# A change to a kernel

A Trainium2 kernel in Tile. Each change is traced through the code before it is run; then its result is given, and at the end why.

## The inputs

From the reference program:

~~~python
D_MODEL = 1024
BATCH = 1
SEQ = 256
DEPTH = 2
RMS_EPS = 1e-6
D_FF = 2816
SSD_WIDTH = D_MODEL
SSD_HEADDIM = 64
SSD_HEADS = SSD_WIDTH // SSD_HEADDIM
SSD_GROUPS = 2
SSD_HPG = SSD_HEADS // SSD_GROUPS
SSD_STATE = 128
SSD_CONV = 5
SSD_CHUNK = 128
SSD_XBC = SSD_WIDTH + 2 * SSD_GROUPS * SSD_STATE
MLA_HEADS = 8
MLA_Q_LORA = D_MODEL // 4
MLA_KV_LORA = D_MODEL // 8
MLA_NOPE = 64
MLA_ROPE = 32
MLA_QK = MLA_NOPE + MLA_ROPE
MLA_V = 64
MLA_WIDTH = MLA_HEADS * MLA_V
ROPE_BASE = 10000.0
ATTN_BLOCK = 128
CONV_WIDTH = D_MODEL // 2
CONV_GROUPS = 8
CONV_K = 3
D_MIX = SSD_WIDTH + MLA_WIDTH + CONV_WIDTH
IN_SIZES = (SSD_WIDTH, SSD_XBC, 2 * SSD_HEADS, MLA_Q_LORA, MLA_KV_LORA, MLA_ROPE, CONV_WIDTH, CONV_WIDTH, CONV_WIDTH)
D_IN = SSD_WIDTH + SSD_XBC + 2 * SSD_HEADS + MLA_Q_LORA + MLA_KV_LORA + MLA_ROPE + 3 * CONV_WIDTH
kernel_name = 'hybrid_ssd_mla_conv_macaron_encoder'
~~~

The reference program's inputs, by name, type and shape:

~~~text
x: float32 [1, 256, 1024]
positions: int32 [1, 256]
ffn1_norm: float32 [2, 1024]
ffn1_w_gate: float32 [2, 1024, 2816]
ffn1_w_up: float32 [2, 1024, 2816]
ffn1_w_down: float32 [2, 2816, 1024]
mix_norm: float32 [2, 1024]
w_in: float32 [2, 1024, 4544]
ssd_conv_w: float32 [2, 5, 1536]
ssd_conv_b: float32 [2, 1536]
ssd_dt_bias: float32 [2, 2, 16]
ssd_a_log: float32 [2, 2, 16]
ssd_d: float32 [2, 16]
ssd_norm: float32 [2, 1024]
mla_q_norm: float32 [2, 256]
mla_w_uq: float32 [2, 256, 768]
mla_kv_norm: float32 [2, 128]
mla_w_ukv: float32 [2, 128, 1024]
mla_q_head_norm: float32 [2, 96]
mla_k_head_norm: float32 [2, 96]
mla_out_norm: float32 [2, 512]
conv_w: float32 [2, 3, 512]
conv_out_norm: float32 [2, 512]
w_out: float32 [2, 2048, 1024]
ffn2_norm: float32 [2, 1024]
ffn2_w_gate: float32 [2, 1024, 2816]
ffn2_w_up: float32 [2, 1024, 2816]
ffn2_w_down: float32 [2, 2816, 1024]
~~~

## The kernel

This version passes the check below. Parts that the changes do not touch are left out, as marked.

~~~python
import math
from contextlib import ExitStack
import concourse.bass as bass
import concourse.tile as tile
from concourse import mybir
from concourse._compat import with_exitstack
from concourse.masks import make_identity
F32 = mybir.dt.float32
F32R = mybir.dt.float32r
I32 = mybir.dt.int32
AF = mybir.ActivationFunctionType
ALU = mybir.AluOpType
AX = mybir.AxisListType
PSUM = bass.MemoryType.PSUM
P = 128
D = 1024
S = 256
NT = S // P
KT = D // P
# ... lines 20 to 24 left out
NH = 8
QK = 96
HALF = 16
OFF_Z, OFF_XBC, OFF_DT = 0, 1024, 2560
OFF_CH, OFF_CB, OFF_CC = 3008, 3520, 4032
# ... lines 30 to 34 left out
KC = -0.703952253
KA, KB, KK = 10.0 / (3.0 * KC ** 2), 5.0 / KC ** 4, 0.375 * KC ** 5
@with_exitstack
def trunk(ctx: ExitStack, tc: tile.TileContext, I: dict, out: bass.AP):
    nc = tc.nc
    V, A, T, G = nc.vector, nc.scalar, nc.tensor, nc.gpsimd
    const = ctx.enter_context(tc.tile_pool(name="const", bufs=1))
    par = ctx.enter_context(tc.tile_pool(name="par", bufs=1))
# ... lines 43 to 48 left out
    ykp = ctx.enter_context(tc.tile_pool(name="yk", bufs=4))
    b4p = ctx.enter_context(tc.tile_pool(name="b4", bufs=6))
    mixp = ctx.enter_context(tc.tile_pool(name="mix", bufs=1))
    sm = ctx.enter_context(tc.tile_pool(name="sm", bufs=8))
    psp = ctx.enter_context(tc.tile_pool(name="ps", bufs=8, space=PSUM))
    uid = [0]
    def nm(s):
        uid[0] += 1
        return f"{s}{uid[0]}"
    def bank():
        return psp.tile([P, 512], F32, tag="ps", name=nm("ps"))
    def t2():
        return t2k.tile([P, 512], F32, tag="t2", name=nm("t2"))
    def t2r():
        return t2k.tile([P, 512], F32R, tag="t2", name=nm("t2r"))
    def t1():
        return t1k.tile([P, S], F32, tag="t1", name=nm("t1"))
    def small(n, dt=F32):
        if n <= 8:
            return sm.tile([P, 8], dt, tag="s8", name=nm("sm"), bufs=48)[:, :n]
        return sm.tile([P, 64], dt, tag="s64", name=nm("sm"))[:, :n]
    x = res.tile([P, NT, D], F32, name="x")
    for t in range(NT):
        for c in range(2):
            cs = slice(c * 512, (c + 1) * 512)
            nc.sync.dma_start(out=x[:, t, cs], in_=I["x"][0, t * P:(t + 1) * P, cs])
    ident = const.tile([P, P], F32, name="ident")
    make_identity(nc, ident)
    def tri(name, op, mult):
        t = const.tile([P, P], F32, name=name)
        G.memset(t, 1.0)
        G.affine_select(out=t, in_=t, compare_op=op, fill=0.0, base=0,
# ... lines 81 to 87 left out
    neg = const.tile([P, 2, P], BF16, name="neg")
    sel = const.tile([P, 32], BF16, name="sel")
    inv = const.tile([P, HALF], F32, name="inv")
    def derived_constants():
        V.tensor_copy(identb, ident)
        for d, m in enumerate((UI, LI)):
            V.tensor_scalar(out=neg[:, d, :], in0=m, scalar1=-1.0, scalar2=1e30, op0=ALU.add, op1=ALU.mult)
        s2 = small(32)
        V.tensor_tensor(out=s2, in0=ident[:, 0:32], in1=ident[:, 32:64], op=ALU.add)
# ... lines 97 to 104 stand in the diff
            m = src.shape[0]
            dma.dma_start(out=rows[n:n + m, :], in_=src)
# ... lines 107 to 115 stand in the diff
    def chunks(a):
        return a.rearrange("(c p) -> c p", p=P)
    def load_params(l, dma):
        prm = params[l]
        pt, at = columns(l, "pt", dma, (
            ("cw", I["ssd_conv_w"][l].rearrange("k (c p) -> (k c) p", p=P)), ("cb", chunks(I["ssd_conv_b"][l])),
            ("mx", chunks(I["mix_norm"][l])), ("f2", chunks(I["ffn2_norm"][l])),
# ... lines 123 to 133 stand in the diff
            dma.dma_start(out=br[:, o:o + m], in_=src.partition_broadcast(P))
            prm[key] = br[:, o:o + m]
            o += m
        V.tensor_scalar(out=prm["gq"], in0=prm["gq"], scalar1=KK * float(QK) ** -0.5, scalar2=None, op0=ALU.mult)
        V.tensor_scalar(out=prm["gk"], in0=prm["gk"], scalar1=KK, scalar2=None, op0=ALU.mult)
    params = [{}, {}]
    columns(0, "f1", nc.scalar, [("f1", chunks(I["ffn1_norm"][0]))], params[0])
    specs = []
    def cols(w, l, c0, n):
        return w[l, :, c0:c0 + n].rearrange("(k p) f -> p k f", p=P)
    def add(ap, shape, units):
        specs.append((ap, shape, units))
    two = [(slice(None), slice(0, P)), (slice(None), slice(P, 256))]
    kk = [(slice(0, 4), slice(None)), (slice(4, 8), slice(None))]
    rr = [(slice(0, 1), slice(None)), (slice(1, 2), slice(None))]
    def rows2(ap):
        add(ap.rearrange("(k p) f -> p k f", p=P), (2, D), rr)
    def spec_ffn(l, n):
        wg, wu, wd = I[f"{n}_w_gate"], I[f"{n}_w_up"], I[f"{n}_w_down"]
        def gu(j):
            add(cols(wg, l, j * 256, 256), (KT, 256), kk if j == 0 else two)
            add(cols(wu, l, j * 256, 256), (KT, 256), kk if j == 0 else two)
        nj = FF // 256
        for j in range(nj):
            gu(j)
            if j > 0:
                rows2(wd[l, (j - 1) * 256:j * 256, :])
        rows2(wd[l, FF - 256:FF, :])
    def spec_mix(l):
        w = I["w_in"]
        for q in range(2):
            add(w[l, q * 512:(q + 1) * 512, OFF_DT:OFF_DT + TQ].rearrange("(k p) f -> p k f", p=P),
                (4, TQ), [(slice(0, 2), slice(None)), (slice(2, 4), slice(None))])
        for c in (4, 5):
            add(cols(w, l, OFF_XBC + c * 256, 256), (KT, 256), two)
# ... lines 169 to 179 stand in the diff
            rows2(I["w_out"][l, c * 256:(c + 1) * 256, :])
    for l in range(DEPTH):
        spec_ffn(l, "ffn1")
# ... lines 183 to 189 stand in the diff
        r = rawp.tile([P, 2048], F32, tag="raw", name=nm("raw"))
        v = r[:, :a * b].rearrange("p (a b) -> p a b", b=b)
        nc.sync.dma_start(out=v, in_=ap)
        raws[c] = v
    def issue_split(i):
        c, u = flat[i]
        while st["dma"] <= min(c + AHEAD_DMA, len(specs) - 1):
            issue_dma(st["dma"])
            st["dma"] += 1
        sa, sb = specs[c][2][u]
        src = raws[c][:, sa, sb]
# ... lines 201 to 208 stand in the diff
            issue_split(st["unit"])
            st["unit"] += 1
    def next_unit():
        prefetch(1 + AHEAD_SPLIT)
        i = st["use"]
        st["use"] += 1
        return units.pop(i)
    def rsqrt_guess(m, n):
        i1 = small(n, I32)
        y = small(n)
        V.tensor_scalar(out=i1, in0=m.bitcast(I32), scalar1=1, scalar2=None,
                        op0=ALU.logical_shift_right)
        V.tensor_scalar(out=y.bitcast(I32), in0=i1, scalar1=-1.0, scalar2=float(0x5F1FFFF9),
                        op0=ALU.mult, op1=ALU.add)
        u = mul_sq(y, m, n)
        y1 = small(n)
        V.scalar_tensor_tensor(out=y1, in0=u, scalar=2.38924456, in1=y, op0=ALU.subtract, op1=ALU.mult)
        return y1
    def mul_sq(y, m, n):
        u = small(n)
        if n == 1:
            V.scalar_tensor_tensor(out=u, in0=y, scalar=m, in1=y, op0=ALU.mult, op1=ALU.mult)
        else:
            t = small(n)
# ... lines 233 to 235 left out
    def rsqrt(m, n):
        y = rsqrt_guess(m, n)
        u = mul_sq(y, m, n)
        w, r = small(n), small(n)
        V.scalar_tensor_tensor(out=w, in0=u, scalar=-KA, in1=u, op0=ALU.add, op1=ALU.mult)
        V.scalar_tensor_tensor(out=r, in0=w, scalar=KB, in1=y, op0=ALU.add, op1=ALU.mult)
        return r
    def mean_rsqrt(ss, n, width):
        m = small(n)
        V.tensor_scalar(out=m, in0=ss, scalar1=1.0 / width, scalar2=EPS, op0=ALU.mult, op1=ALU.add)
        return rsqrt(m, n)
    def split_evac(hi, lo, ps):
        A.activation(out=hi, in_=ps, func=AF.Copy)
        V.tensor_tensor(out=lo, in0=ps, in1=hi.bitcast(F32), op=ALU.subtract)
    def split_scaled(hi, lo, ps, g):
        A.activation(out=hi, in_=ps, func=AF.Copy, scale=g)
        V.scalar_tensor_tensor(out=lo, in0=ps, scalar=g, in1=hi.bitcast(F32), op0=ALU.mult, op1=ALU.subtract)
    def mm3(o, sh, sl, mh, ml, start, stop):
        T.matmul(o, sh, mh, start=start, stop=False)
        T.matmul(o, sh, ml, start=False, stop=False)
        T.matmul(o, sl, mh, start=False, stop=stop)
    def tsl(t):
        return slice(t * P, (t + 1) * P)
    def new_h():
        return res.tile([P, KT, 2, S], F32R, tag="h", name=nm("h"))
    def norm_scale(t):
# ... lines 262 to 274 stand in the diff
        for kt in range(KT):
            T.matmul(ps[kt // 4][:, tsl(kt % 4)], x[:, t, tsl(kt)], dg, start=True, stop=True)
        for kt in range(KT):
            split_scaled(h[:, kt, 0, tsl(t)], h[:, kt, 1, tsl(t)], ps[kt // 4][:, tsl(kt % 4)], gain(kt))
    class Norm:
        def __init__(self, gain):
            self.gain, self.dg, self.h = gain, {}, None
# ... lines 282 to 291 stand in the diff
        wh, wl = w
        for c in range(2):
            cs = slice(c * 512, (c + 1) * 512)
            T.matmul(acc[t][c], yh[:, tsl(t)], wh[:, 0, cs], start=first, stop=False)
            T.matmul(acc[t][c], yh[:, tsl(t)], wl[:, 0, cs], start=False, stop=False)
        for c in range(2):
            cs = slice(c * 512, (c + 1) * 512)
            T.matmul(acc[t][c], yl[:, tsl(t)], wh[:, 0, cs], start=False, stop=last)
    def residual(acc, t, scale):
        for c in range(2):
# ... lines 302 to 332 stand in the diff
            first.append(a)
        def turn():
            pT = bank()
            for j in range(2):
                for t in range(NT):
                    T.transpose(pT[:, j * S + t * P:j * S + (t + 1) * P], first[t][:, tsl(j)], ident)
            for j in range(2):
                act_split(pT[:, j * S:(j + 1) * S])
        acc = None
        for jj in range(1, nj):
            if jj in beside:
                beside[jj]()
            p = {}
            for which in range(2):
                for s in range(2):
                    wh, wl = next_unit()
                    p[which, s] = bank()[:, :S]
                    for kt in range(KT):
                        mm3(p[which, s], wh[:, kt, :], wl[:, kt, :], h[:, kt, 0, :], h[:, kt, 1, :],
                            kt == 0, kt == KT - 1)
# ... lines 353 to 355 left out
                a = t1()
                gate_up(p[0, s], p[1, s], a)
                act_split(a)
            if jj == 1:
                acc = acc_tiles()
            if jj < nj - 1:
                for j in (jj * 2 - 2, jj * 2 - 1):
                    w = next_unit()
# ... lines 364 to 372 stand in the diff
            T.matmul(pd, h[:, kt, 1, tsl(t)], wh, start=False, stop=kt == KT - 1)
    cos = const.tile([P, NT, HALF], F32, name="cos")
    sin = const.tile([P, NT, HALF], F32, name="sin")
    def rope_tables():
        posi = const.tile([P, NT], I32, name="posi")
        nc.gpsimd.dma_start(out=posi, in_=I["positions"].rearrange("b (t p) -> p (b t)", p=P))
        pos = const.tile([P, NT], F32, name="pos")
        V.tensor_copy(pos, posi)
        c1, c2 = 6.28125, 0.0019350051879882812
        c3 = 2 * math.pi - c1 - c2
        for t in range(NT):
            ang = small(HALF)
            V.tensor_scalar(out=ang, in0=inv, scalar1=pos[:, t:t + 1], scalar2=None, op0=ALU.mult)
            for dst, turn, shift in ((sin, 0.0, 0.0), (cos, 0.25, math.pi / 2)):
                k0, k = small(HALF), small(HALF)
# ... lines 388 to 390 left out
                V.tensor_scalar(out=k, in0=k0, scalar1=MAGIC, scalar2=None, op0=ALU.subtract)
                r = ang
                for cc in (c1, c2, c3):
                    r1 = small(HALF)
                    V.scalar_tensor_tensor(out=r1, in0=k, scalar=-cc, in1=r, op0=ALU.mult, op1=ALU.add)
                    r = r1
                r2, r3 = small(HALF), small(HALF)
                V.tensor_scalar(out=r2, in0=r, scalar1=shift, scalar2=3.1415925, op0=ALU.add, op1=ALU.min)
                V.tensor_scalar(out=r3, in0=r2, scalar1=-3.1415925, scalar2=None, op0=ALU.max)
                A.activation(out=dst[:, t, :], in_=r3, func=AF.Sin)
    def transpose_split(srcs, dst, gain):
        for q in range(2):
            ps = bank()
            for k in range(2):
                for t in range(NT):
                    c = (q * 2 + k) * P
                    T.transpose(ps[:, k * S + t * P:k * S + (t + 1) * P], srcs[t][:, c:c + P], ident)
            for k in range(2):
                split_scaled(dst[:, q * 2 + k, 0, :], dst[:, q * 2 + k, 1, :], ps[:, k * S:(k + 1) * S], gain(q * 2 + k))
    def new_yT():
        return ykp.tile([P, 4, 2, S], F32R, tag="yk", name=nm("yT"))
    def v3(a):
        return a.rearrange("p (t c) -> p t c", t=NT)
    def g3(a):
# ... lines 415 to 430 stand in the diff
        latT = []
        ssl = small(4)
        ms = small(4)
        for t in range(NT):
            for k, (a, b) in enumerate(((32, 288), (288, 416))):
                sq = t1()[:, :b - a]
                A.activation(out=sq, in_=tq[t][:, a:b], func=AF.Square, accum_out=ssl[:, t * 2 + k:t * 2 + k + 1])
                V.tensor_scalar(out=ms[:, t * 2 + k:t * 2 + k + 1], in0=ssl[:, t * 2 + k:t * 2 + k + 1],
                                scalar1=1.0 / (b - a), scalar2=EPS, op0=ALU.mult, op1=ALU.add)
        rl = rsqrt(ms, 4)
        qln, kln = t2(), t1()
        for t in range(NT):
            V.tensor_scalar(out=qln[:, t * S:(t + 1) * S], in0=tq[t][:, 32:288], scalar1=rl[:, t * 2:t * 2 + 1],
                            scalar2=KK, op0=ALU.mult, op1=ALU.mult)
            V.tensor_scalar(out=kln[:, tsl(t)], in0=tq[t][:, 288:416], scalar1=rl[:, t * 2 + 1:t * 2 + 2],
                            scalar2=KK, op0=ALU.mult, op1=ALU.mult)
        ea = small(64)[:, :32]
        A.activation(out=ea, in_=prm["al"], func=AF.Exp)
        V.tensor_scalar(out=ea[:, 0:16], in0=ea[:, 0:16], scalar1=-1.0, scalar2=None, op0=ALU.mult)
        xr = small(64)
        for t in range(NT):
            V.tensor_tensor(out=xr[:, t * 32:t * 32 + 32], in0=tq[t][:, 0:32], in1=prm["dtb"], op=ALU.add)
        ax, e, dd, rc, s_, z_ = (small(64) for _ in range(6))
        V.scalar_tensor_tensor(out=ax, in0=xr, scalar=-1.0, in1=xr, op0=ALU.mult, op1=ALU.max)
        A.activation(out=e, in_=ax, func=AF.Exp, scale=-1.0)
        V.tensor_scalar(out=dd, in0=e, scalar1=2.0, scalar2=None, op0=ALU.add)
        V.reciprocal(out=rc, in_=dd)
        V.tensor_tensor(out=s_, in0=e, in1=rc, op=ALU.mult)
        V.tensor_tensor(out=z_, in0=s_, in1=s_, op=ALU.mult)
        q_ = small(64)
        V.tensor_scalar(out=q_, in0=z_, scalar1=1.0 / 17, scalar2=None, op0=ALU.mult)
        for k in range(7, 0, -1):
            q1 = small(64)
            V.scalar_tensor_tensor(out=q1, in0=q_, scalar=1.0 / (2 * k + 1), in1=z_, op0=ALU.add, op1=ALU.mult)
            q_ = q1
        lg, mx = small(64), small(64)
        V.scalar_tensor_tensor(out=lg, in0=q_, scalar=1.0, in1=s_, op0=ALU.add, op1=ALU.mult)
        V.tensor_scalar(out=mx, in0=xr, scalar1=0.0, scalar2=None, op0=ALU.max)
        dt = mixp.tile([P, NT, 32], F32, tag="dt", name=nm("dt"))
        V.scalar_tensor_tensor(out=dt, in0=v3(lg), scalar=2.0, in1=v3(mx), op0=ALU.mult, op1=ALU.add)
        dA = mixp.tile([P, NT, 32], F32, tag="dA", name=nm("dA"))
        V.tensor_tensor(out=dA, in0=dt, in1=ea.unsqueeze(1).to_broadcast([P, NT, 32]), op=ALU.mult)
        chan, S_ = {}, {}
        def xbc_unit(ct):
            wh, wl = next_unit()
            ps = bank()[:, :S]
            for kt in range(KT):
                mm3(ps, wh[:, kt, :], wl[:, kt, :], h[:, kt, 0, :], h[:, kt, 1, :], kt == 0, kt == KT - 1)
            ac = t1()
            A.activation(out=ac, in_=ps, func=AF.Identity, scale=col("cw", 24 + ct), bias=col("cb", ct))
            for k in (0, 1, 3, 4):
                sh = k - 2
                o0, o1 = max(0, -sh), S - max(0, sh)
                V.scalar_tensor_tensor(out=ac[:, o0:o1], in0=ps[:, o0 + sh:o1 + sh], scalar=col("cw", k * 12 + ct),
                                       in1=ac[:, o0:o1], op0=ALU.mult, op1=ALU.add)
            th = t1()
            A.activation(out=th, in_=ac, func=AF.Tanh)
            V.scalar_tensor_tensor(out=th, in0=th, scalar=1.0, in1=ac, op0=ALU.add, op1=ALU.mult)
            chan[ct] = th
        def decays():
            psd = bank()
            T.matmul(psd[:, 0:16], SL, dA[:, 0, 0:16], start=True, stop=True)
            T.matmul(psd[:, 16:32], UI, dA[:, 1, 0:16], start=True, stop=True)
            T.matmul(psd[:, 32:48], SU, dA[:, 1, 16:32], start=True, stop=True)
            T.matmul(psd[:, 48:64], LI, dA[:, 0, 16:32], start=True, stop=True)
# ... lines 496 to 510 left out
            V.tensor_copy(F3[:, :, 64:96], v3(r2))
        def f3_transpose():
            ps = psp.tile([P, 1024], BF16, tag="ps", name=nm("psb"))
            for t in range(NT):
                T.transpose(ps[:96, tsl(t)], S_["F3"][:, t, :], identb)
            F3T = mixp.tile([96, S], BF16, tag="F3T", name=nm("F3T"))
            A.activation(out=F3T, in_=ps[:96, :S], func=AF.Copy)
            S_["F3T"] = F3T
        def latents():
            for c in range(3):
                ps = bank()[:, :S]
                for t in range(NT):
                    src = qln[:, t * S + c * P:t * S + (c + 1) * P] if c < 2 else kln[:, tsl(t)]
                    T.transpose(ps[:, tsl(t)], src, ident)
                r = t2r()
                split_scaled(r[:, :S], r[:, S:], ps, col("qn", c))
                latT.append((r[:, :S], r[:, S:]))
        def cb_products():
            psc, psb = bank(), bank()
            for g in range(2):
                for t in range(NT):
                    q = (g * 2 + t) * P
                    T.matmul(psc[:, q:q + P], chan[8 + g][:, tsl(t)], chan[10 + g][:, tsl(t)], start=True, stop=True)
                    T.transpose(psb[:, q:q + P], chan[8 + g][:, tsl(t)], ident)
            S_["cb"], S_["Bn"] = t2(), t2()
            A.activation(out=S_["cb"], in_=psc, func=AF.Copy)
            A.activation(out=S_["Bn"], in_=psb, func=AF.Copy)
        def x_tokens(g):
            for t in range(NT):
                if g == 0:
                    S_["xs", t] = b4p.tile([P, D], F32, tag="b4", name=nm("xs"))
                ps = bank()
                for k in range(4):
                    T.transpose(ps[:, tsl(k)], chan[g * 4 + k][:, tsl(t)], ident)
                A.activation(out=S_["xs", t][:, g * 512:(g + 1) * 512], in_=ps, func=AF.Copy)
        qk, vv = {}, []
        def mla_project():
            uq = [next_unit(), next_unit()]
            ukv = next_unit()
            ssq = small(32)
            for t in range(NT):
                qt = b4p.tile([P, D], F32, tag="b4", name=nm("q"))[:, :768]
                for c in range(2):
                    ps = bank()[:, :384]
                    cs = slice(c * 384, (c + 1) * 384)
                    for k in range(2):
                        mm3(ps, latT[k][0][:, tsl(t)], latT[k][1][:, tsl(t)], uq[k][0][:, 0, cs], uq[k][1][:, 0, cs],
                            k == 0, k == 1)
                    A.activation(out=qt[:, cs], in_=ps, func=AF.Copy)
                kt_ = b4p.tile([P, D], F32, tag="b4", name=nm("k"))[:, :768]
                k3 = kt_.rearrange("p (h f) -> p h f", h=NH)
                v = t2().rearrange("p (h f) -> p h f", h=NH)
                for c in range(2):
                    ps = bank()
                    cs = slice(c * 512, (c + 1) * 512)
                    mm3(ps, latT[2][0][:, tsl(t)], latT[2][1][:, tsl(t)], ukv[0][:, 0, cs], ukv[1][:, 0, cs], True, True)
                    p4 = ps.rearrange("p (h f) -> p h f", h=4)
                    A.activation(out=k3[:, c * 4:c * 4 + 4, 0:64], in_=p4[:, :, 0:64], func=AF.Copy)
                    A.activation(out=v[:, c * 4:c * 4 + 4, :], in_=p4[:, :, 64:128], func=AF.Copy)
                V.tensor_copy(k3[:, :, 64:96], tq[t][:, 416:448].unsqueeze(1).to_broadcast([P, NH, 32]))
                vv.append(v)
                qk["q", t], qk["k", t] = qt, kt_
                for i, tt in enumerate((qt, kt_)):
                    for c in range(2):
                        sq = t2()[:, :384]
                        A.activation(out=sq, in_=tt[:, c * 384:(c + 1) * 384], func=AF.Square)
                        o = (t * 2 + i) * 8 + c * 4
                        V.tensor_reduce(out=ssq[:, o:o + 4], in_=sq.rearrange("p (h f) -> p h f", h=4), axis=AX.X, op=ALU.add)
# ... lines 579 to 602 stand in the diff
            tt = qkT[key] = ykp.tile([P, 4, 512], F32, tag="yk", name=nm("qkT"))
            for hp in range(4):
                ps = bank()
# ... lines 606 to 612 stand in the diff
                S_["sums"] = mixp.tile([P, NT, NH], F32, tag="sums", name=nm("sums"))
            qT, kT = qkT["q"][:, hh // 2], qkT["k"][:, hh // 2]
            o = (hh % 2) * S
# ... lines 616 to 627 stand in the diff
                T.transpose(ps[:, tsl(q)], pr_[hh][:, tsl(q)], ident)
            pr_[hh] = t2()
            A.activation(out=pr_[hh], in_=ps, func=AF.Copy)
        def mla_values(hh):
            if hh == 0:
                S_["po"] = [bank() for _ in range(NT)]
            for t in range(NT):
                for kt in range(NT):
                    T.matmul(S_["po"][t][:, hh * 64:(hh + 1) * 64], pr_[hh][:, tsl(t * 2 + kt)],
                             vv[kt][:, hh, :], start=kt == 0, stop=kt == NT - 1)
            del pr_[hh]
        yT = {}
        def mla_out():
            rsum, ss = small(16), small(16)
            V.reciprocal(out=rsum, in_=S_["sums"].rearrange("p t h -> p (t h)"))
            for t in range(NT):
                sq = t2()
                A.activation(out=sq, in_=S_["po"][t], func=AF.Square)
                V.tensor_reduce(out=ss[:, t * 8:t * 8 + 8], in_=g3(sq), axis=AX.X, op=ALU.add)
            m1, m2, m3 = small(16), small(16), small(16)
            V.tensor_tensor(out=m1, in0=ss, in1=rsum, op=ALU.mult)
            V.tensor_tensor(out=m2, in0=m1, in1=rsum, op=ALU.mult)
            rs = mean_rsqrt(m2, 16, 64)
            V.tensor_tensor(out=m3, in0=rs, in1=rsum, op=ALU.mult)
            on = [t2() for _ in range(NT)]
# ... lines 653 to 655 left out
        def mla_end():
            yT["mla"] = new_yT()
            transpose_split(S_["on"], yT["mla"], lambda k: col("mn", k))
        un = {}
        def conv_unit(key, ct):
            wh, wl = next_unit()
            ps = bank()[:, :S]
            for kt in range(KT):
                mm3(ps, wh[:, kt, :], wl[:, kt, :], h[:, kt, 0, :], h[:, kt, 1, :], kt == 0, kt == KT - 1)
            if key == "cc":
                un[ct] = t1()
                A.activation(out=un[ct], in_=ps, func=AF.Copy)
            elif key == "ch":
                pr, ac = t1(), t1()
                V.tensor_tensor(out=pr, in0=ps, in1=un[ct], op=ALU.mult)
                A.activation(out=ac, in_=pr, func=AF.Copy, scale=col("w3", 4 + ct))
                V.scalar_tensor_tensor(out=ac[:, 1:], in0=pr[:, :S - 1], scalar=col("w3", ct), in1=ac[:, 1:],
                                       op0=ALU.mult, op1=ALU.add)
                V.scalar_tensor_tensor(out=ac[:, :S - 1], in0=pr[:, 1:], scalar=col("w3", 8 + ct), in1=ac[:, :S - 1],
                                       op0=ALU.mult, op1=ALU.add)
                un[ct] = ac
            else:
                V.tensor_tensor(out=un[ct], in0=ps, in1=un[ct], op=ALU.mult)
        def conv_out():
            ps, ss = [bank() for _ in range(NT)], small(16)
            for t in range(NT):
                for k in range(4):
                    T.transpose(ps[t][:, tsl(k)], un[k][:, tsl(t)], ident)
                sq = t2()
                A.activation(out=sq, in_=ps[t], func=AF.Square)
                V.tensor_reduce(out=ss[:, t * 8:t * 8 + 8], in_=g3(sq), axis=AX.X, op=ALU.add)
            rs = mean_rsqrt(ss, 16, 64)
            yn = [t2() for _ in range(NT)]
            for t in range(NT):
                V.tensor_tensor(out=g3(yn[t]), in0=g3(ps[t]), in1=hb(rs[:, t * 8:t * 8 + 8]), op=ALU.mult)
            S_["yn"] = yn
        def conv_end():
# ... lines 693 to 695 left out
        def ssd_states(t):
# ... lines 697 to 704 left out
        def ssd_states2(t):
# ... lines 706 to 712 left out
        def ssd_states3(t):
# ... lines 714 to 734 left out
        def ssd_decay(hh):
            g = hh // 8
            if hh % 8 == 0:
                ssd_begin(g)
            pf = bank()
            for d in range(2):
                c = d * 16 + hh
                T.matmul(pf[:, d * S:(d + 1) * S], identb, neg[:, d, :].unsqueeze(1).to_broadcast([P, NT, P]),
                         start=True, stop=False)
                T.matmul(pf[:, d * S:(d + 1) * S], sel[:96, c:c + 1].to_broadcast([96, P]), S_["F3T"], start=False, stop=True)
            E = t2()
            for d in range(2):
                for t in range(NT):
                    q = tsl(d * 2 + t)
                    A.activation(out=E[:, q], in_=pf[:, q], func=AF.Exp, bias=S_["nF"][:, t, d * 16 + hh:d * 16 + hh + 1])
            M = t2()
            V.tensor_tensor(out=M.rearrange("p (d q) -> p d q", d=2), in0=E.rearrange("p (d q) -> p d q", d=2),
                            in1=S_["cb"][:, g * S:(g + 1) * S].unsqueeze(1).to_broadcast([P, 2, S]), op=ALU.mult)
            Ms[hh] = M
        def ssd_head(hh):
            g, i = hh // 8, hh % 8
            if i == 0:
                S_["py", g] = [bank() for _ in range(NT)]
            M = Ms.pop(hh)
            hs = slice(i * 64, (i + 1) * 64)
            for t in range(NT):
                for d in range(2):
                    T.matmul(S_["py", g][t][:, hs], M[:, tsl(d * 2 + t)], S_["xd", g][t, d][:, hs], start=d == 0, stop=d == 1)
        sz = []
        def z_unit(c, t):
            if t == 0:
                S_["z"] = [next_unit(), next_unit()]
            if c == 0:
                sz.append(b4p.tile([P, D], F32, tag="b4", name=nm("sz")))
            un = S_["z"]
            ps = bank()[:, :S]
            tokens_mm(ps, h, t, lambda kt: (un[kt // 4][0][:, kt % 4, :], un[kt // 4][1][:, kt % 4, :]))
            th = t1()
            A.activation(out=th, in_=ps, func=AF.Tanh, scale=0.5)
            V.scalar_tensor_tensor(out=sz[t][:, c * S:(c + 1) * S], in0=th, scalar=1.0, in1=ps, op0=ALU.add, op1=ALU.mult)
        def ssd_end(g):
            gs = slice(g * 512, (g + 1) * 512)
            src = []
            for t in range(NT):
                o = o1[t][:, gs]
                V.tensor_tensor(out=o, in0=o, in1=S_["py", g][t], op=ALU.add)
                V.scalar_tensor_tensor(out=o, in0=o, scalar=0.5, in1=sz[t][:, gs], op0=ALU.mult, op1=ALU.mult)
                sq, ss = t2(), small(1)
                A.activation(out=sq, in_=o, func=AF.Square, accum_out=ss)
                rs = mean_rsqrt(ss, 1, 512)
                V.tensor_scalar(out=o, in0=o, scalar1=rs, scalar2=KK, op0=ALU.mult, op1=ALU.mult)
                src.append(o)
            S_["src", g] = src
        def ssd_turn(g):
            yT["ssd", g] = new_yT()
            transpose_split(S_["src", g], yT["ssd", g], lambda k: col("sn", g * 4 + k))
        acc = []
        def out_unit(key, k):
            if not acc:
                acc.extend(acc_tiles())
# ... lines 795 to 845 stand in the diff
    def setup1():
        columns(1, "f1", nc.gpsimd, [("f1", chunks(I["ffn1_norm"][1]))], params[1])
        load_params(1, nc.gpsimd)
    order = ctx.enter_context(tc.manual_schedule(engines={mybir.EngineType.PE}))
    norm = Norm(lambda k: params[0]["f1"](k))
    for t in range(NT):
# ... lines 852 to 868 stand in the diff
        'mla_out_norm', 'conv_w', 'conv_out_norm', 'w_out',
        'ffn2_norm', 'ffn2_w_gate', 'ffn2_w_up', 'ffn2_w_down']
def kernel(**inputs):
    import numpy as _np
    import concourse.bacc as _bacc
    from concourse.bass_utils import run_bass_kernel_spmd as _run
    nc = _bacc.Bacc("TRN2", target_bir_lowering=False, num_devices=1)
    arrays, aps = {}, {}
    for name in _INS:
# ... lines 878 to 885 left out
~~~

## The check

Each version is built for the chip and then run in the instruction-level simulator with its race detector on. The run must end, and the outputs must be finite and agree with the reference within bounds. A version can fail by a data race, a semaphore race, a deadlock, NaN or inf, wrong values, a read of memory that it has not written, or a refusal by the build. The simulator fills memory that was never written with NaN and refuses most reads of bytes that still belong to an earlier tile. Tile gives a tile its slot at its first write; tiles of one tag take their slots in the order in which the code first writes them, while other ready work may be reordered; a deadlock over slots is found when the kernel is built.

## Change 1, to the kernel above

~~~diff
--- before.py
+++ after.py
@@ -97,8 +97,8 @@
         V.tensor_tensor(out=sel, in0=s2, in1=ident[:, 64:96], op=ALU.add)
         for i in range(HALF):
             G.memset(inv[:, i:i + 1], float(10000.0 ** (-i / HALF)))
-    def columns(l, name, dma, srcs, prm):
-        rows = t2()[:, :P]
+    def columns(l, name, dma, srcs, prm, width=P):
+        rows = t2()[:, :width]
         n = 0
         at = {}
         for key, src in srcs:
@@ -107,9 +107,9 @@
             at[key] = n
             n += m
         ps = bank()
-        T.transpose(ps[:, :n], rows[:n, :], ident[:n, :n])
-        pt = par.tile([P, n], F32, name=f"{name}{l}")
-        V.tensor_copy(pt, ps[:, :n])
+        T.transpose(ps[:width, :n], rows[:n, :], ident[:n, :n])
+        pt = par.tile([width, n], F32, name=f"{name}{l}")
+        V.tensor_copy(pt, ps[:width, :n])
         for key, n0 in at.items():
             prm[key] = lambda i=0, n0=n0: pt[:, n0 + i:n0 + i + 1]
         return pt, at
@@ -123,11 +123,15 @@
             ("qn", chunks(I["mla_q_norm"][l])), ("kvn", chunks(I["mla_kv_norm"][l])),
             ("w3", I["conv_w"][l].rearrange("k (c p) -> (k c) p", p=P)), ("sn", chunks(I["ssd_norm"][l])),
             ("mn", chunks(I["mla_out_norm"][l])), ("cn", chunks(I["conv_out_norm"][l]))), prm)
+        hd, _ = columns(l, "hd", dma, (("cgq", I["mla_q_head_norm"][l:l + 1]), ("cgk", I["mla_k_head_norm"][l:l + 1])), prm, QK)
+        V.tensor_scalar(out=hd[:64, 0:1], in0=hd[:64, 0:1], scalar1=KK * float(QK) ** -0.5, scalar2=None, op0=ALU.mult)
+        V.tensor_scalar(out=hd[:64, 1:2], in0=hd[:64, 1:2], scalar1=KK, scalar2=None, op0=ALU.mult)
+        G.memset(hd[64:QK, :], 1.0)
         for n0, n1, c in ((at["cw"], at["cw"] + 72, 0.5), (at["mn"], at["mn"] + 8, KK)):
             V.tensor_scalar(out=pt[:, n0:n1], in0=pt[:, n0:n1], scalar1=c, scalar2=None, op0=ALU.mult)
-        br = par.tile([P, 272], F32, name=f"br{l}")
+        br = par.tile([P, 144], F32, name=f"br{l}")
         o = 0
-        for key, src in (("gq", I["mla_q_head_norm"][l]), ("gk", I["mla_k_head_norm"][l]),
+        for key, src in (("gq", I["mla_q_head_norm"][l, 64:QK]), ("gk", I["mla_k_head_norm"][l, 64:QK]),
                          ("dtb", I["ssd_dt_bias"][l].rearrange("a b -> (a b)")),
                          ("al", I["ssd_a_log"][l].rearrange("a b -> (a b)")), ("d", I["ssd_d"][l])):
             m = src.shape[0]
@@ -169,11 +173,11 @@
         add(I["mla_w_uq"][l].rearrange("(k p) f -> p k f", p=P), (2, 768), rr)
         add(I["mla_w_ukv"][l].rearrange("(k p) f -> p k f", p=P), (1, 1024),
             [(slice(0, 1), slice(None))])
-        for c in (0, 1, 2, 3):
-            add(cols(w, l, OFF_XBC + c * 256, 256), (KT, 256), two)
-        for q in range(2):
-            for off in (OFF_CC, OFF_CH, OFF_CB):
-                add(cols(w, l, off + q * 256, 256), (KT, 256), two)
+        for i in range(6):
+            if i < 4:
+                add(cols(w, l, OFF_XBC + i * 256, 256), (KT, 256), two)
+            off = (OFF_CC, OFF_CH, OFF_CB)[i % 3] + i // 3 * 256
+            add(cols(w, l, off, 256), (KT, 256), two)
         for c in range(4):
             add(cols(w, l, OFF_Z + c * 256, 256), (KT, 256), kk)
         for c in (6, 7, 4, 5, 0, 1, 2, 3):
@@ -183,7 +187,7 @@
         spec_mix(l)
         spec_ffn(l, "ffn2")
     raws, units = {}, {}
-    st = {"dma": 0, "unit": 0, "use": 0}
+    st = {"dma": 0, "unit": 0, "use": 0, "pool": lambda i: False, "gate_act": None, "gate_dve": None}
     flat = [(c, u) for c, s in enumerate(specs) for u in range(len(s[2]))]
     def issue_dma(c):
         ap, (a, b), _ = specs[c]
@@ -201,8 +205,14 @@
         _, a, b = src.shape
         hi = whi.tile([P, 1024], F32R, tag="whi", name=nm("whi"))[:, :a * b].rearrange("p (a b) -> p a b", b=b)
         lo = wlo.tile([P, 1024], F32R, tag="wlo", name=nm("wlo"))[:, :a * b].rearrange("p (a b) -> p a b", b=b)
-        A.activation(out=hi, in_=src, func=AF.Copy)
-        V.tensor_tensor(out=lo, in0=src, in1=hi.bitcast(F32), op=ALU.subtract)
+        i_hi = A.activation(out=hi, in_=src, func=AF.Copy)
+        E = G if st["pool"](i) else V
+        i_lo = E.tensor_tensor(out=lo, in0=src, in1=hi.bitcast(F32), op=ALU.subtract)
+        for ins, gate in ((i_hi, st["gate_act"]), (i_lo, st["gate_dve"])):
+            if gate is not None and ins.ins.engine == gate.ins.engine:
+                tc.add_manual_dep(ins.ins, gate.ins.name,
+                                  mybir.DependencyInfo(mybir.DependencyClass.NoSync, mybir.DependencyReason.DATA),
+                                  reason="splits behind the norm")
         units[i] = (hi, lo)
     def prefetch(n):
         while st["unit"] <= min(st["use"] + n, len(flat)) - 1:
@@ -262,13 +272,14 @@
         ss = small(2)
         junk = t2()
         for c in range(2):
-            A.activation(out=junk, in_=x[:, t, c * 512:(c + 1) * 512], func=AF.Square, accum_out=ss[:, c:c + 1])
+            st["gate_act"] = A.activation(out=junk, in_=x[:, t, c * 512:(c + 1) * 512], func=AF.Square,
+                                          accum_out=ss[:, c:c + 1])
         m0, m = small(1), small(1)
         V.tensor_scalar(out=m0, in0=ss[:, 0:1], scalar1=1.0 / D, scalar2=EPS, op0=ALU.mult, op1=ALU.add)
         V.scalar_tensor_tensor(out=m, in0=ss[:, 1:2], scalar=1.0 / D, in1=m0, op0=ALU.mult, op1=ALU.add)
         r = rsqrt(m, 1)
         dg = t1()[:, :P]
-        V.tensor_scalar(out=dg, in0=ident, scalar1=r, scalar2=KK, op0=ALU.mult, op1=ALU.mult)
+        st["gate_dve"] = V.tensor_scalar(out=dg, in0=ident, scalar1=r, scalar2=KK, op0=ALU.mult, op1=ALU.mult)
         return dg
     def normed(h, t, dg, gain):
         ps = [bank() for _ in range(2)]
@@ -282,10 +293,18 @@
         def ready(self, t):
             self.dg[t] = norm_scale(t)
         def get(self, t):
-            if self.h is None:
-                self.h = new_h()
-            normed(self.h, t, self.dg[t], self.gain)
+            if t in self.dg:
+                if self.h is None:
+                    self.h = new_h()
+                normed(self.h, t, self.dg.pop(t), self.gain)
             return self.h
+    class Store:
+        @staticmethod
+        def ready(t):
+            nc.sync.dma_start(out=out[0, tsl(t), :], in_=x[:, t, :])
+        @staticmethod
+        def get(t):
+            pass
     def acc_tiles():
         return [[bank() for _ in range(2)] for _ in range(NT)]
     def down(acc, t, yh, yl, w, first, last):
@@ -302,31 +321,36 @@
             xs_ = x[:, t, c * 512:(c + 1) * 512]
             V.scalar_tensor_tensor(out=xs_, in0=acc[t][c], scalar=scale, in1=xs_,
                                    op0=ALU.mult, op1=ALU.add)
-    def finish(acc, tail, scale, after):
+    def finish(acc, tail, scale, nxt):
         for t in range(NT):
             for i, (yh, yl, w) in enumerate(tail):
+                if t == 1 and i == len(tail) - 1:
+                    nxt.get(0)
                 down(acc, t, yh, yl, w, False, i == len(tail) - 1)
             residual(acc, t, scale)
-            after(t)
+            nxt.ready(t)
     def gate_up(pg, pu, a):
         sg = t1()
         A.activation(out=sg, in_=pg, func=AF.Silu)
         V.tensor_tensor(out=a, in0=pu, in1=sg, op=ALU.mult)
-    def ffn(norm, scale, after, beside={}):
+    def ffn(norm, scale, nxt, beside={}):
         nj = FF // 256
         acts = []
         def act_split(src):
             ar = t2r()
             split_evac(ar[:, :S], ar[:, S:], src)
             acts.append((ar[:, :S], ar[:, S:]))
-        gu = [[next_unit(), next_unit()] for _ in range(2)]
-        first = []
+        gu, first = [], []
         for t in range(NT):
             h = norm.get(t)
             pp = []
-            for un in gu:
+            for i in range(2):
+                if t == 0:
+                    gu.append([next_unit(), next_unit()])
+                un = gu[i]
                 pd = bank()[:, :S]
-                tokens_mm(pd, h, t, lambda kt: (un[kt // 4][0][:, kt % 4, :], un[kt // 4][1][:, kt % 4, :]))
+                tokens_mm(pd, h, t, lambda kt: (un[kt // 4][0][:, kt % 4, :], un[kt // 4][1][:, kt % 4, :]),
+                          (lambda: norm.get(1)) if t == 0 and i == 1 else None)
                 pp.append(pd)
             a = t1()
             gate_up(*pp, a)
@@ -364,9 +388,11 @@
                     for t in range(NT):
                         down(acc, t, *acts[j], w, j == 0, False)
         tail = [(*acts[(nj - 2) * 2 + i], next_unit()) for i in range(4)]
-        finish(acc, tail, scale, after)
-    def tokens_mm(pd, h, t, w):
+        finish(acc, tail, scale, nxt)
+    def tokens_mm(pd, h, t, w, before_last=None):
         for kt in range(KT):
+            if kt == KT - 2 and before_last:
+                before_last()
             wh, wl = w(kt)
             T.matmul(pd, h[:, kt, 0, tsl(t)], wh, start=kt == 0, stop=False)
             T.matmul(pd, h[:, kt, 0, tsl(t)], wl, start=False, stop=False)
@@ -415,16 +441,19 @@
         return a.rearrange("p (h f) -> p h f", h=8)
     def hb(a):
         return a.unsqueeze(2).to_broadcast([P, 8, 64])
-    def mixer(l, norm, after):
+    def mixer(l, norm, nxt):
         prm = params[l]
         def col(key, i=0):
             return prm[key](i)
-        un = [next_unit() for _ in range(4)]
-        tq = []
+        tq, un = [], []
+        def tq_unit(kt):
+            if kt // 2 == len(un):
+                un.append(next_unit())
+            return un[kt // 2][0][:, kt % 2, :], un[kt // 2][1][:, kt % 2, :]
         for t in range(NT):
             h = norm.get(t)
             ps = bank()[:, :TQ]
-            tokens_mm(ps, h, t, lambda kt: (un[kt // 2][0][:, kt % 2, :], un[kt // 2][1][:, kt % 2, :]))
+            tokens_mm(ps, h, t, tq_unit, (lambda: norm.get(1)) if t == 0 else None)
             tt = t2()[:, :TQ]
             A.activation(out=tt, in_=ps, func=AF.Copy)
             tq.append(tt)
@@ -579,24 +608,26 @@
             S_["rs"] = mean_rsqrt(ssq, 32, QK)
             for t in range(NT):
                 mla_rope(t)
+        def rope_gains():
+            for key in ("q", "k"):
+                g = prm["g" + key]
+                tab = S_["tab", key] = mixp.tile([P, 4, NT, HALF], F32, tag="tab" + key, name=nm("tab"))
+                for j, (fn, o) in enumerate(((cos, 0), (sin, HALF), (sin, 0), (cos, HALF))):
+                    G.tensor_tensor(out=tab[:, j], in0=fn, in1=g[:, o:o + HALF].unsqueeze(1).to_broadcast([P, NT, HALF]), op=ALU.mult)
         def mla_rope(t):
-            for i, (key, gain) in enumerate((("q", prm["gq"]), ("k", prm["gk"]))):
+            for i, key in enumerate(("q", "k")):
                 t3 = qk[key, t].rearrange("p (h f) -> p h f", h=NH)
-                rs = S_["rs"][:, (t * 2 + i) * 8:(t * 2 + i) * 8 + 8]
-                V.tensor_tensor(out=t3, in0=t3, in1=rs.unsqueeze(2).to_broadcast([P, NH, QK]), op=ALU.mult)
-                V.tensor_tensor(out=t3, in0=t3, in1=gain.unsqueeze(1).to_broadcast([P, NH, QK]), op=ALU.mult)
+                if key == "k":
+                    rs = S_["rs"][:, t * 16 + 8:t * 16 + 16]
+                    V.tensor_tensor(out=t3, in0=t3, in1=rs.unsqueeze(2).to_broadcast([P, NH, QK]), op=ALU.mult)
                 x1, x2 = t3[:, :, 64:80], t3[:, :, 80:96]
-                cb = cos[:, t, :].unsqueeze(1).to_broadcast([P, NH, HALF])
-                sb = sin[:, t, :].unsqueeze(1).to_broadcast([P, NH, HALF])
                 rt = t2()
-                ra, rb, rc_, rd = (rt[:, tsl(j)].rearrange("p (h f) -> p h f", h=NH) for j in range(4))
-                E = G
-                E.tensor_tensor(out=ra, in0=x1, in1=cb, op=ALU.mult)
-                E.tensor_tensor(out=rb, in0=x2, in1=sb, op=ALU.mult)
-                E.tensor_tensor(out=rc_, in0=x1, in1=sb, op=ALU.mult)
-                E.tensor_tensor(out=rd, in0=x2, in1=cb, op=ALU.mult)
-                E.tensor_tensor(out=x1, in0=ra, in1=rb, op=ALU.subtract)
-                E.tensor_tensor(out=x2, in0=rc_, in1=rd, op=ALU.add)
+                r = [rt[:, tsl(j)].rearrange("p (h f) -> p h f", h=NH) for j in range(4)]
+                for j in range(4):
+                    G.tensor_tensor(out=r[j], in0=(x1, x2, x1, x2)[j],
+                                    in1=S_["tab", key][:, j, t, :].unsqueeze(1).to_broadcast([P, NH, HALF]), op=ALU.mult)
+                G.tensor_tensor(out=x1, in0=r[0], in1=r[1], op=ALU.subtract)
+                G.tensor_tensor(out=x2, in0=r[2], in1=r[3], op=ALU.add)
                 qk[key, t] = t3
         qkT = {}
         def mla_transpose(key):
@@ -606,7 +637,7 @@
                 for i in range(2):
                     for t in range(NT):
                         T.transpose(ps[:QK, i * S + t * P:i * S + (t + 1) * P], qk[key, t][:, hp * 2 + i, :], ident)
-                A.activation(out=tt[:QK, hp, :], in_=ps[:QK, :], func=AF.Copy)
+                A.activation(out=tt[:QK, hp, :], in_=ps[:QK, :], func=AF.Copy, scale=prm["cg" + key]())
         pr_ = {}
         def mla_scores(hh):
             if hh == 0:
@@ -616,12 +647,14 @@
             ps = bank()
             for t in range(NT):
                 T.matmul(ps[:, t * S:(t + 1) * S], qT[:QK, o + t * P:o + (t + 1) * P], kT[:QK, o:o + S], start=True, stop=True)
-            mxn = small(2)
-            V.tensor_reduce(out=mxn, in_=v3(ps), axis=AX.X, op=ALU.max, negate=True)
+            mx0, mxn = small(2), small(2)
+            V.tensor_reduce(out=mx0, in_=v3(ps), axis=AX.X, op=ALU.max, negate=True)
+            rs = S_["rs"].rearrange("p (t c) -> p t c", t=NT)[:, :, hh]
+            V.tensor_tensor(out=mxn, in0=mx0, in1=rs, op=ALU.mult)
             p_ = pr_[hh] = t2()
             for t in range(NT):
                 A.activation(out=p_[:, t * S:(t + 1) * S], in_=ps[:, t * S:(t + 1) * S], func=AF.Exp,
-                             bias=mxn[:, t:t + 1], accum_out=S_["sums"][:, t, hh:hh + 1])
+                             scale=rs[:, t:t + 1], bias=mxn[:, t:t + 1], accum_out=S_["sums"][:, t, hh:hh + 1])
         def mla_turn(hh):
             ps = bank()
             for q in range(4):
@@ -795,51 +828,50 @@
             w = next_unit()
             for t in range(NT):
                 down(acc, t, yT[key][:, k, 0, :], yT[key][:, k, 1, :], w, key == "cv" and k == 0, False)
-        main = [lambda c=c: xbc_unit(c) for c in (8, 9, 10, 11)]
-        main += [mla_project]
-        main += [lambda c=c: xbc_unit(c) for c in range(8)]
-        main += [lambda k=k, c=q * 2 + s: conv_unit(k, c) for q in range(2) for k in ("cc", "ch", "cb") for s in range(2)]
+        main = [lambda c=c: xbc_unit(c) for c in (8, 9, 10, 11)] + [mla_project]
+        for i in range(6):
+            if i < 4:
+                main += [lambda c=c: xbc_unit(c) for c in (2 * i, 2 * i + 1)]
+            main += [lambda k=("cc", "ch", "cb")[i % 3], c=c: conv_unit(k, c) for c in (i // 3 * 2, i // 3 * 2 + 1)]
         main += [lambda c=c, t=t: z_unit(c, t) for c in range(4) for t in range(NT)]
         main += [lambda key=key, k=k: out_unit(key, k) for key in ("cv", "mla", ("ssd", 0)) for k in range(4)]
-        X, C, Z, O = 5, 13, 25, 33
         side = {}
         def at(i, f, *args):
             side.setdefault(i, []).append(lambda: f(*args))
+        at(1, rope_gains)
         at(3, latents)
-        at(X + 2, decays)
-        at(X + 2, cb_products)
-        at(X + 4, f3_transpose)
-        at(X + 5, x_tokens, 0)
-        at(X + 6, mla_transpose, "q")
-        at(X + 7, mla_transpose, "k")
-        at(C + 2, x_tokens, 1)
+        at(7, cb_products)
+        at(9, decays)
+        at(12, f3_transpose)
+        at(11, mla_transpose, "q")
+        at(12, mla_transpose, "k")
+        at(14, x_tokens, 0)
+        at(22, x_tokens, 1)
         for i in range(NH):
-            at(C + 1 + i, mla_scores, i)
-            at(C + 2 + i, mla_turn, i)
-            at(C + 3 + i, mla_values, i)
+            at(13 + i, mla_scores, i)
+            at(14 + i, mla_turn, i)
+            at(15 + i, mla_values, i)
         for t in range(NT):
-            at(C + 7 + t, ssd_states, t)
-            at(C + 8 + t, ssd_states2, t)
-            at(C + 9 + t, ssd_states3, t)
-        at(C + 11, mla_out)
-        at(C + 14, mla_end)
-        at(Z + 2, conv_out)
-        at(Z + 4, conv_end)
+            at(23 + t, ssd_states, t)
+            at(24 + t, ssd_states2, t)
+            at(25 + t, ssd_states3, t)
+        at(23, mla_out)
+        at(26, mla_end)
+        at(27, conv_out)
+        at(30, conv_end)
         for i in range(16):
-            at(C + 9 + i, ssd_decay, i)
-            at(C + 11 + i, ssd_head, i)
+            at(22 + i, ssd_decay, i)
+            at(24 + i, ssd_head, i)
         for g in range(2):
-            at(C + 19 + 8 * g, ssd_end, g)
-            at(C + 21 + 8 * g, ssd_turn, g)
+            at(32 + 8 * g, ssd_end, g)
+            at(35 + 8 * g, ssd_turn, g)
         for i, m in enumerate(main):
             for f in side.pop(i, []):
                 f()
             m()
         assert not side, side
         y = yT["ssd", 1]
-        finish(acc, [(y[:, k, 0, :], y[:, k, 1, :], next_unit()) for k in range(4)], 1.0, after)
-    def store(t):
-        nc.sync.dma_start(out=out[0, tsl(t), :], in_=x[:, t, :])
+        finish(acc, [(y[:, k, 0, :], y[:, k, 1, :], next_unit()) for k in range(4)], 1.0, nxt)
     def setup0():
         derived_constants()
         load_params(0, nc.gpsimd)
@@ -852,17 +884,17 @@
         norm.ready(t)
     for l in range(DEPTH):
         nxt = Norm(lambda k, l=l: params[l]["mx"](k))
-        ffn(norm, 0.5, nxt.ready, {2: setup0, 3: rope_tables, 4: setup1} if l == 0 else {})
+        ffn(norm, 0.5, nxt, {2: setup0, 3: rope_tables, 4: setup1} if l == 0 else {})
         norm = nxt
         nxt = Norm(lambda k, l=l: params[l]["f2"](k))
-        mixer(l, norm, nxt.ready)
+        mixer(l, norm, nxt)
         norm = nxt
         if l + 1 < DEPTH:
             nxt = Norm(lambda k, l=l: params[l + 1]["f1"](k))
-            ffn(norm, 0.5, nxt.ready)
+            ffn(norm, 0.5, nxt)
             norm = nxt
         else:
-            ffn(norm, 0.5, store)
+            ffn(norm, 0.5, Store)
 _INS = ['x', 'positions', 'ffn1_norm', 'ffn1_w_gate', 'ffn1_w_up', 'ffn1_w_down', 'mix_norm', 'w_in',
         'ssd_conv_w', 'ssd_conv_b', 'ssd_dt_bias', 'ssd_a_log', 'ssd_d', 'ssd_norm',
         'mla_q_norm', 'mla_w_uq', 'mla_kv_norm', 'mla_w_ukv', 'mla_q_head_norm', 'mla_k_head_norm',
~~~

### Trace

1. The hunks in order.
- `columns` gains `width`: `rows` (tag t2), one bank, `pt` of shape `[width, n]`.
- `load_params`: new `hd` `[96, 2]`; `br` shrinks to 144 columns; `gq` and `gk` keep features 64:96.
- `spec_mix`: xbc and conv weights interleaved.
- `issue_split`, `norm_scale`: NoSync edges to `gate_act` and `gate_dve`.
- `Norm.get` pops `dg`; `Store` replaces `store`.
- `finish`, `ffn`, `tokens_mm`, `mixer` head: `normed` moves earlier, units are fetched lazily.
- `rope_gains`, `mla_rope`, `mla_transpose`, `mla_scores`: new `tabq`/`tabk`; gains and the q `rs` move.
- New `main` and `side` schedule; callers pass `nxt`.

2. Is `hd` fully written? The sources `[l:l + 1]` are `[1, 96]`, so `m = 1` and rows 0 and 1 are loaded. `T.transpose(ps[:96, :2], rows[:2, :], ident[:2, :2])` reads only those. `V.tensor_copy(pt, ps[:width, :n])` fills all 96×2. VectorE scales partitions 0:64. `G.memset(hd[64:QK, :], 1.0)` writes SBUF from partition 64, which GpSimd may reach. `cgq` and `cgk` are `[96, 1]` and match the 96 partitions of `tt[:QK, hp, :]`.

3. The width of `br`: the old 272 is 96+96+32+32+16, and the new sum 32+32+32+32+16 is 144. The two tables add 512 B each per partition and the two `br` tiles drop 512 B each, so growth is tiny.

4. Do units match their consumers? The specs for i=0 give xbc columns 0:256, then `OFF_CC`; `main` has xbc 0,1 (steps 5,6), then cc 0,1 (7,8). For i=3 the specs give xbc 768 and `OFF_CC+256`; `main` has xbc 6,7 (17,18) and cc 2,3 (19,20). For i=5 they give `OFF_CB+256` and cb 2,3 (23,24). Per channel tile the order stays cc, ch, cb. z occupies 25–32 and out 33–44. `tq_unit` fetches at kt 0,2,4,6 for t=0 and never for t=1, all before `un = {}` rebinds the name. Four units, as specified.

5. Can the manual edges form a cycle? Each edge runs from a newly traced split to a gate traced earlier on the same engine. The units that feed the `residual` ahead of a gate were split before it: `tail` calls `next_unit()` before `finish` runs. `st["pool"]` is always False, so `E` is VectorE. The edges all point backwards in trace order.

6. The earlier `normed`. In `finish`, `nxt.get(0)` runs at t=1, i=3, after `residual(acc, 0)` and `nxt.ready(0)`, so `dg[0]` exists. It takes two banks beside at most four of `acc`, six of eight. Its `start=True` matmuls hit other tiles than the open `acc[1]` groups. The Trainium skill, "PSUM — Partial Sum Buffer", says such a flag clears bits only in the bank written, so those groups keep accumulating. The last readers of the old `h` (gate/up matmuls, or `z_unit` at 32) precede it on TensorE. `norm.get(1)` at kt=6 writes `tsl(1)` while the matmuls read `tsl(0)`; the later `get(1)` finds `dg` empty and returns `h`. The gains `mx`, `f2` and layer 1's `f1` are defined by `setup0` and `setup1` at jj=2 and 4, before the first `finish`.

7. Rope algebra. The tables are cos·g1, sin·g2, sin·g1, cos·g2, paired with `(x1, x2, x1, x2)`. This gives x1·g1·cos − x2·g2·sin and x1·g1·sin + x2·g2·cos, as before. `gq` still carries `KK * QK ** -0.5`, and `hd` is 1.0 on 64:96, so no gain is applied twice. `rope_gains` at step 1 precedes `mla_project` at 4, and `rope_tables` ran in the first `ffn`.

8. Indices of `rs`. `o = (t * 2 + i) * 8 + c * 4` puts q at t·16+0..7 and k at t·16+8..15. The k slice `t * 16 + 8:t * 16 + 16` agrees. The view `[:, :, hh]` picks columns hh and 16+hh, the q entries, and score partitions are q tokens. The Trainium skill, "ScalarE: Activation LUTs", allows both scale and bias as per-partition operands and computes `scale * in + bias`.

9. What sign has `rs`? KC is −0.704, so KK = 0.375·(−0.1729) = −0.0648. `y1 = (u − 2.389)·y` is negative. In `rsqrt`, u ≈ 2.018, w = (2.018 − 6.727)·2.018 = −9.50, and w + KB = 10.86, so `r` is negative. The true score is `rs·ps`, with `ps` carrying the negative KK of q. The exponent is `rs·ps + rs·(−max ps)` = rs·(ps − max ps) ≥ 0: the shift is the row minimum of the true score, not the maximum.

10. Does that overflow? Softmax is unchanged by any per-row shift, and `mla_out` divides by `sums`. Normalised q and k have length √96, so with unit gains a score is at most 96/√96 = 9.8 in size and the exponent at most 19.6, about 3e8. `po` is then at most about 256·3e8·|v| ≈ 8e10·|v|. Its square summed over 64 columns is near 4e23·v², far below 3e38. The gain values are not printed; even in the worst alignment the square overflows only with gains well above one. The values stay finite and equal.

11. Producers before consumers in `side`. `cb_products` (7) follows chan 8–11 (0–3). `x_tokens 0` (14) follows chan 3 (10), and `x_tokens 1` (22) follows chan 7 (18) and is registered before `ssd_decay(0)` at 22. Transposes at 11 and 12 precede scores at 13–20; values end at 22 and `mla_out` is at 23. `conv_out` (27) follows cb 3 (24), and `conv_end` (30) precedes 33. `ssd_turn` at 35 and 43 precedes its uses at 41 and in `finish`. `ssd_begin(0)` at 22 now precedes `ssd_states` (23–26); those bodies are left out.

12. Slots. PSUM: `po` is held 15–23, `py` 0 over 24–32, `py` 1 over 32–40, `acc` from 33; the tail of this is as before. Tag yk (4): `qkT` ends at 20, mla starts at 26, cv at 30, ssd0 at 35, ssd1 at 43; at most three are live. Tag b4 (6): the four q/k tiles end at 12, before `xs` at 14. Tag s64 (8): `rs` now holds one slot through step 20, across `decays` at 9, whose body is partly left out. Tag t1: at step 21 chan 4–7, `un` 0–3, `pr` and `ac` are live, at least ten tiles; the old order peaked at six of chan 0–7, `un`, `pr` and `ac`. The `bufs` of `t1k` is left out.

13. Weighing. No printed line yields a certain fault. A slot deadlock on t1 or s64 at build is possible but rests on the unseen `bufs` of `t1k` and on the partly unseen body of `decays`, and the `ssd_begin` order rests on unseen bodies. The riskiest new access is the `Exp` with `scale=rs[:, t:t + 1]` and an inverted shift. It is closed by `S_["rs"] = mean_rsqrt(ssq, 32, QK)`, which bounds the exponent near 20, and by the division through `rsum`. The forecast is a pass, with a slot deadlock the likeliest alternative.

Verdict before the run: it passes the check (chance of passing: 62 in 100).

### Result

The version produced NaN or inf.

~~~text
NonfiniteError: dt.float32@ps605_3373_set:[[512, 128], [1, 512]]_acted has 41845 nonfinite elements, 63.85040283203125%
~~~

## Trying a fix

Step 9 names the inverted shift; step 10's unit-gain bound wrongly clears it. The 41845 nonfinite elements in `ps605`, 128 by 512, likely come from `mla_out` squaring `S_["po"]`, where large unnormalised `Exp` sums overflow. With `rs` negative, the bias needs the row minimum of `ps`, so exponents stay nonpositive.

~~~diff
--- before.py
+++ after.py
@@ -649,5 +649,5 @@
                 T.matmul(ps[:, t * S:(t + 1) * S], qT[:QK, o + t * P:o + (t + 1) * P], kT[:QK, o:o + S], start=True, stop=True)
             mx0, mxn = small(2), small(2)
-            V.tensor_reduce(out=mx0, in_=v3(ps), axis=AX.X, op=ALU.max, negate=True)
+            V.tensor_reduce(out=mx0, in_=v3(ps), axis=AX.X, op=ALU.min, negate=True)
             rs = S_["rs"].rearrange("p (t c) -> p t c", t=NT)[:, :, hh]
             V.tensor_tensor(out=mxn, in0=mx0, in1=rs, op=ALU.mult)
~~~

The exponent becomes `rs` times (`ps` minus its row minimum). With `rs` negative this is at most about zero, so each row sum is near one or more and `po` stays at the scale of `v`. No tile or space is added. `ALU.min` with `negate=True` is a form not printed before, a small risk. A second fault in the magnitude of `ps`, or one later in the schedule, could still show as wrong values. Chance of passing: 80 in 100.

The patched version passed the check.

The run confirms that a shift by the row minimum of `ps` removes the overflow; that `mla_out` was where it showed stays inferred, and the patched version was not run on a chip. The patch cures the fault and gives up no part of the change. It relies on `rsqrt` staying negative. The try put `po` too low: it is still unnormalised, so with row sums up to 256 it can reach 256 times the largest |v|, not just the scale of `v`; that bound no longer grows with the gains in `hd`, `gq` and `gk`. No other printed place needs mending, and no hunk was tested alone.

## Why change 1 failed

The deciding rule is arithmetic, and the sign comes from the printed code: subtracting the row maximum guards `Exp` only under a positive scale. The Trainium skill, "ScalarE: Activation LUTs", gives the argument as scale·in + bias. Before the change, `rs` and `KK` both multiplied q before the score matmul, so `ps` was the true score and its scale was one. The overflow is fp32 arithmetic, so a chip would be harmed too (not run).

The trace in hindsight. Step 9 found the inverted shift. Step 10 dismissed it: "The values stay finite and equal." Its bound of 19.6 held only "with unit gains", values it admitted were not printed.

"Gains well above one" overstated the margin. In the worst alignment the square of `po` overflows once an `Exp` value reaches about 1.8e19/256 ≈ 7e16, an exponent near 39 for |v| = 1. That is a gain product of about 2, or 1.4 each.

Step 13 was false in saying that `mean_rsqrt(ssq, 32, QK)` "bounds the exponent near 20": the gains in `hd`, `gq` and `gk` are applied outside that norm. The printed code showed a guard valid for all inputs replaced by none, with `po` squared before `rsum` divides it. An unclosed overflow should have ranked first.

The slot deadlock named as the alternative did not arise: the failing version built, and the patched version keeps the same schedule.

To carry over. When a factor moves into the `scale` of an `Exp` that is guarded by a subtracted row maximum, work out its sign: a negative scale turns the subtracted maximum into the minimum. Do not close that overflow with a bound that assumes unprinted gains equal one, least of all where unnormalised sums are squared later.
